# Rebalancing the tail of the recurrent mixer across the Scalar, Vector and Pool engines: first output-projection weight split, scan inputs, gating order

A Trainium2 kernel in raw Bass, reviewed for correctness before it was run.

## The reference

~~~python
import jax, jax.numpy as jnp
from jax import lax
import numpy as np
D_MODEL = 1024
BATCH = 1
SEQ = 256
DEPTH = 2
GRID_W = 64
N_META = 16
HEAD_DIM = 64
N_Q_HEADS = D_MODEL // HEAD_DIM
N_KV_HEADS = 4
GROUP = N_Q_HEADS // N_KV_HEADS
QKV_WIDTH = (N_Q_HEADS + 2 * N_KV_HEADS) * HEAD_DIM
Q_BLOCK = 128
ROPE_AXIS = HEAD_DIM // 2
ROPE_THETA = 10000.0
D_RNN = D_MODEL
N_RG_BLOCKS = 4
RG_BW = D_RNN // N_RG_BLOCKS
CONV_W = 4
CONV_LEFT = 2
RG_C = 8.0
D_FF = 2816
N_ATTN = (DEPTH + 1) // 2
N_REC = DEPTH // 2
NORM_EPS = 1e-6
kernel_name = "hybrid_gqa_rglru_macaron_encoder"
def rms_norm(x, g):
    xf = x.astype(jnp.float32)
    y = xf * lax.rsqrt(jnp.mean(xf * xf, axis=-1, keepdims=True) + NORM_EPS)
    return (y * g.astype(jnp.float32)).astype(x.dtype)
def swiglu(x, w_in, w_out):
    h = x @ w_in
    return (jax.nn.silu(h[..., :D_FF]) * h[..., D_FF:]) @ w_out
def axial_rope_tables(n_tok):
    rows = n_tok // GRID_W
    row = jnp.repeat(jnp.arange(rows, dtype=jnp.float32), GRID_W)
    col = jnp.tile(jnp.arange(GRID_W, dtype=jnp.float32), rows)
    zeros = jnp.zeros((N_META,), jnp.float32)
    row = jnp.concatenate([zeros, row])
    col = jnp.concatenate([zeros, col])
    inv = 1.0 / (ROPE_THETA ** (jnp.arange(0, ROPE_AXIS, 2, dtype=jnp.float32) / ROPE_AXIS))
    theta = jnp.concatenate([row[:, None] * inv, col[:, None] * inv], axis=-1)
    return jnp.cos(theta), jnp.sin(theta)
def apply_rope(x, cos, sin):
    shape = (1, cos.shape[0]) + (1,) * (x.ndim - 3) + (ROPE_AXIS,)
    c = cos.reshape(shape).astype(x.dtype)
    s = sin.reshape(shape).astype(x.dtype)
    x1, x2 = x[..., :ROPE_AXIS], x[..., ROPE_AXIS:]
    return jnp.concatenate([x1 * c - x2 * s, x1 * s + x2 * c], axis=-1)
def attention_mixer(x, w_qkv, q_gain, k_gain, w_o, cos, sin):
    B, L, _ = x.shape
    qkv = x @ w_qkv
    q = qkv[..., :N_Q_HEADS * HEAD_DIM].reshape(B, L, N_KV_HEADS, GROUP, HEAD_DIM)
    k = qkv[..., N_Q_HEADS * HEAD_DIM:(N_Q_HEADS + N_KV_HEADS) * HEAD_DIM].reshape(B, L, N_KV_HEADS, HEAD_DIM)
    v = qkv[..., (N_Q_HEADS + N_KV_HEADS) * HEAD_DIM:].reshape(B, L, N_KV_HEADS, HEAD_DIM)
    q = apply_rope(rms_norm(q, q_gain), cos, sin) * (HEAD_DIM ** -0.5)
    k = apply_rope(rms_norm(k, k_gain), cos, sin)
    def attend(qb):
        s = jnp.einsum('bqhgd,bkhd->bhgqk', qb, k).astype(jnp.float32)
        p = jax.nn.softmax(s, axis=-1).astype(v.dtype)
        return jnp.einsum('bhgqk,bkhd->bqhgd', p, v)
    o_meta = attend(q[:, :N_META])
    n_real = L - N_META
    n_blk = n_real // Q_BLOCK
    qr = q[:, N_META:].reshape(B, n_blk, Q_BLOCK, N_KV_HEADS, GROUP, HEAD_DIM).swapaxes(0, 1)
    o_real = lax.map(attend, qr).swapaxes(0, 1).reshape(B, n_real, N_KV_HEADS, GROUP, HEAD_DIM)
    o = jnp.concatenate([o_meta, o_real], axis=1).reshape(B, L, N_Q_HEADS * HEAD_DIM)
    return o @ w_o
def _lin_combine(left, right):
    a1, b1 = left
    a2, b2 = right
    return a1 * a2, a2 * b1 + b2
def recurrent_mixer(x, w_in, conv_w, conv_b, gate_w, gate_b, lam, w_out):
    B, L, _ = x.shape
    u = x @ w_in
    gate = jax.nn.gelu(u[..., :D_RNN])
    xr = u[..., D_RNN:]
    xp = jnp.pad(xr, ((0, 0), (CONV_LEFT, CONV_W - 1 - CONV_LEFT), (0, 0)))
    xc = conv_b + sum(xp[:, j:j + L] * conv_w[j] for j in range(CONV_W))
    xb = xc.reshape(B, L, N_RG_BLOCKS, RG_BW)
    g = jnp.einsum('blhi,dghij->dgblhj', xb, gate_w).reshape(2, 2, B, L, D_RNN)
    g = jax.nn.sigmoid((g + gate_b[:, :, None, None, :]).astype(jnp.float32))
    r, i = g[:, 0], g[:, 1]
    log_a = -RG_C * r * jax.nn.softplus(-lam.astype(jnp.float32))[:, None, None, :]
    a = jnp.exp(log_a)
    b = jnp.sqrt(-jnp.expm1(2.0 * log_a)) * i * xc.astype(jnp.float32)[None]
    _, h_f = lax.associative_scan(_lin_combine, (a[0], b[0]), axis=1)
    _, h_b = lax.associative_scan(_lin_combine, (a[1], b[1]), axis=1, reverse=True)
    y = (h_f + h_b).astype(x.dtype) * gate
    return y @ w_out
def setup_inputs(seed: int = 0) -> dict:
    key = jax.random.key(seed)
    ks = jax.random.split(key, 20)
    nrm = lambda k, shape, fan_in: jax.random.normal(k, shape, jnp.float32) * (fan_in ** -0.5)
    a0 = jax.random.uniform(ks[14], (N_REC, 2, D_RNN), jnp.float32, 0.9, 0.999)
    return {
        "x": jax.random.normal(ks[0], (BATCH, SEQ, D_MODEL), jnp.float32),
        "meta_tokens": jax.random.normal(ks[1], (N_META, D_MODEL), jnp.float32),
        "norm_gains": 1.0 + 0.05 * jax.random.normal(ks[2], (DEPTH, 6, D_MODEL), jnp.float32),
        "ffn_w_in": nrm(ks[3], (DEPTH, 2, D_MODEL, 2 * D_FF), D_MODEL),
        "ffn_w_out": nrm(ks[4], (DEPTH, 2, D_FF, D_MODEL), D_FF),
        "attn_w_qkv": nrm(ks[5], (N_ATTN, D_MODEL, QKV_WIDTH), D_MODEL),
        "attn_q_gain": 1.0 + 0.05 * jax.random.normal(ks[6], (N_ATTN, HEAD_DIM), jnp.float32),
        "attn_k_gain": 1.0 + 0.05 * jax.random.normal(ks[7], (N_ATTN, HEAD_DIM), jnp.float32),
        "attn_w_o": nrm(ks[8], (N_ATTN, N_Q_HEADS * HEAD_DIM, D_MODEL), N_Q_HEADS * HEAD_DIM),
        "rec_w_in": nrm(ks[9], (N_REC, D_MODEL, 2 * D_RNN), D_MODEL),
        "rec_conv_w": nrm(ks[10], (N_REC, CONV_W, D_RNN), CONV_W),
        "rec_conv_b": 0.01 * jax.random.normal(ks[11], (N_REC, D_RNN), jnp.float32),
        "rec_gate_w": nrm(ks[12], (N_REC, 2, 2, N_RG_BLOCKS, RG_BW, RG_BW), RG_BW),
        "rec_gate_b": 0.01 * jax.random.normal(ks[13], (N_REC, 2, 2, D_RNN), jnp.float32),
        "rec_lambda": jnp.log(a0) - jnp.log1p(-a0),
        "rec_w_out": nrm(ks[15], (N_REC, D_RNN, D_MODEL), D_RNN),
    }
def reference(x, meta_tokens, norm_gains, ffn_w_in, ffn_w_out, attn_w_qkv, attn_q_gain,
              attn_k_gain, attn_w_o, rec_w_in, rec_conv_w, rec_conv_b, rec_gate_w,
              rec_gate_b, rec_lambda, rec_w_out):
    B, n_tok, _ = x.shape
    h = jnp.concatenate([jnp.broadcast_to(meta_tokens.astype(x.dtype)[None], (B, N_META, D_MODEL)), x], axis=1)
    cos, sin = axial_rope_tables(n_tok)
    for layer in range(DEPTH):
        g = norm_gains[layer]
        h = h + 0.5 * rms_norm(swiglu(rms_norm(h, g[0]), ffn_w_in[layer, 0], ffn_w_out[layer, 0]), g[1])
        hn = rms_norm(h, g[2])
        if layer % 2 == 0:
            j = layer // 2
            m = attention_mixer(hn, attn_w_qkv[j], attn_q_gain[j], attn_k_gain[j], attn_w_o[j], cos, sin)
        else:
            j = layer // 2
            m = recurrent_mixer(hn, rec_w_in[j], rec_conv_w[j], rec_conv_b[j], rec_gate_w[j],
                                rec_gate_b[j], rec_lambda[j], rec_w_out[j])
        h = h + rms_norm(m, g[3])
        h = h + 0.5 * rms_norm(swiglu(rms_norm(h, g[4]), ffn_w_in[layer, 1], ffn_w_out[layer, 1]), g[5])
    return h[:, N_META:]
_drawn_inputs = setup_inputs
def setup_inputs(seed=0):
    import zlib
    import numpy as np
    out = dict(_drawn_inputs(seed))
    spreads = {}
    factors = {'rec_conv_b': 4.296, 'rec_gate_b': 34.252}
    for name, (base, spread) in spreads.items():
        noise = np.random.default_rng([zlib.crc32(name.encode()), seed]).standard_normal(out[name].shape)
        drawn = base * np.exp(spread * noise) if base else spread * noise
        out[name] = __import__('jax').numpy.asarray(drawn.astype(out[name].dtype))
    for name, factor in factors.items():
        out[name] = (out[name] * factor).astype(out[name].dtype)
    return out
~~~

## The kernel before

This version passed the check below.

Parts that the change does not touch are left out, as marked.

~~~python
from contextlib import ExitStack
import numpy as np
import concourse.bass as bass
from concourse import mybir
ALU = mybir.AluOpType
ACT = mybir.ActivationFunctionType
F32 = mybir.dt.float32
F32R = mybir.dt.float32r
AX_X = mybir.AxisListType.X
P = 128
D = 1024
KC = D // P
SEQ = 256
META = 16
L = SEQ + META
FF = 2816
FC = FF // P
HD = 64
NKV = 4
GROUP = 4
QT_N = D // P
KT_N = NKV * HD // P
QKT = KT_N + QT_N
CONVW = 4
CONVL = 2
NB = 4
GRID_W = 64
THETA = 10000.0
EPS = 1e-6
WEIGHT_SLOTS = 4
UNIT_TILES = 16
OUT_K = (6, 6, 5, 5)
TOK = [(0, P), (P, P), (2 * P, L - 2 * P)]
KT = 96
KTOK = [0, KT, L - KT]
OVERLAP = 2 * KT - KTOK[2]
FFN_IN_UNITS = FC
FFN_OUT_UNITS = 4 * len(OUT_K)
FFN_UNITS = FFN_IN_UNITS + FFN_OUT_UNITS
U_QKV = FFN_UNITS
U_WO = U_QKV + 6
U_FFN = [0, U_WO + 4, U_WO + 4 + FFN_UNITS, 0]
U_REC = U_FFN[2] + FFN_UNITS
REC_ORDER = ["x0", "x1", "e0", "g0", "g1", "x2", "x3", "e1", "g2", "g3", "e2", "e3"]
U_ROUT = U_REC + len(REC_ORDER)
U_FFN[3] = U_ROUT + 4
UNITS = U_FFN[3] + FFN_UNITS
GAIN = lambda layer, i, c: (layer * 6 + i) * KC + c
V_CONVW, V_CONVB, V_GATEB, V_LAM, V_QG, V_KG = 0, 32, 40, 72, 88, 89
VB = 90
C_ID, C_ONES, C_BONES, C_ROT, C_COS, C_SIN = 0, P, P + 1, P + 3, 2 * P + 3, 2 * P + 3 + L
C_N = 2 * P + 3 + 2 * L
NPROJ = 6
TILES_S = 9
# ... lines 55 to 77 left out
def build(nc, x, meta, gains, ffn_in, ffn_out, w_qkv, q_gain, k_gain, w_o, rec_in, conv_w, conv_b,
          gate_w, gate_b, lam, rec_out, consts, out):
    ctx = ExitStack()
    with ctx:
        def sb(name, shape, dt=F32):
            return ctx.enter_context(nc.sbuf_tensor(name, shape, dt))
        def sem(name):
            return ctx.enter_context(nc.semaphore(name))
        h = sb("h", [P, KC, L])
        xh, xl = sb("xh", [P, KC, L], F32R), sb("xl", [P, KC, L], F32R)
        raw = sb("raw", [P, WEIGHT_SLOTS, UNIT_TILES * P])
        wh = sb("wh", [P, WEIGHT_SLOTS, UNIT_TILES * P], F32R)
        wl = sb("wl", [P, WEIGHT_SLOTS, UNIT_TILES * P], F32R)
        mg = sb("mg", [P, KC, L])
# ... lines 92 to 115 left out
        with nc.sbuf_tensor("ah", [P, FC, L], F32R) as ah, nc.sbuf_tensor("al", [P, FC, L], F32R) as al:
            pass
        with nc.sbuf_tensor("tok_in", [P, 3, D], F32) as tok_in, nc.sbuf_tensor("vrow", [96, 2, P], F32) as vrow, \
                nc.sbuf_tensor("tok_out", [P, 2, D], F32) as tok_out:
            pass
        with nc.sbuf_tensor("qt", [P, QT_N, L], F32) as qt, nc.sbuf_tensor("kd", [P, NKV, L], F32) as kd, \
                nc.sbuf_tensor("vt", [KT, 3, NKV * HD], F32) as vt, nc.sbuf_tensor("pt", [KT, 2, 3, GROUP, L], F32) as pt:
            pass
        with nc.sbuf_tensor("xch", [P, 2, 2, L], F32R) as xch, nc.sbuf_tensor("xcl", [P, 2, 2, L], F32R) as xcl, \
                nc.sbuf_tensor("xc", [P, 2, 2, L], F32) as xc, nc.sbuf_tensor("gr", [P, 2, 2, 2, L], F32) as gr, \
                nc.sbuf_tensor("gi", [P, 2, 2, 2, L], F32) as gi, nc.sbuf_tensor("gw", [P, 2, 2, 2, L], F32) as gw, \
                nc.sbuf_tensor("gm", [P, 2, 2, 2, L], F32) as gm:
            pass
        ctx.enter_context(nc.sbuf_tensor("region", [P, 2 * FC * L], F32))
        bank = [ctx.enter_context(nc.psum_tensor(f"bank{i}", [P, 512], F32)) for i in range(8)]
        SUM_POST, SUM_PRE = bank[6], bank[7]
        SC = 384
        QSUM, ROTB, QSCALE = bank[5], bank[6], bank[7]
        S_BANK = (bank[0], bank[1], bank[6], bank[7])
# ... lines 135 to 138 left out
        cos = cst[:, C_COS:C_COS + L]
        sin = cst[:, C_SIN:C_SIN + L]
        qp, qs, qn, qc = tmp[:, 0:2, :], tmp[:, 2:4, :], tmp[:, 4:6, :], tmp[:, 6:8, :]
        gp, sl, up, aa = qp, qs, qn, qc
        ys = tmp
        s_in, s_vec = sem("gains_landed"), sem("vectors_landed")
        table_loaded, warm_set = sem("table_loaded"), sem("warm_set")
        s_rope = sem("rotary_tables_landed")
        s_xin = sem("tokens_landed")
        landed = [sem(f"landed{i}") for i in range(WEIGHT_SLOTS)]
        wh_ready, w_ready, out_unit_used = sem("wh_ready"), sem("w_ready"), sem("out_unit_used")
        vecs_t, x_trans = sem("vecs_transposed"), sem("x_transposed")
        lam_a, lam_v = sem("lambda_act"), sem("lambda_dve")
        h_ready, xh_ready, x_ready = sem("h_ready"), sem("xh_ready"), sem("x_ready")
        hsq_ready, hacc_step, pre_sum, pre_root, rc_ready, r_spread, r_ready = (sem(n) for n in (
            "hsq_ready", "hacc_step", "pre_sum", "pre_root", "rc_ready", "r_spread", "r_ready"))
        gu_done, gate_scaled, silu_done, up_scaled, a_full, ah_ready, a_ready = (sem(n) for n in (
            "gu_done", "gate_scaled", "silu_done", "up_scaled", "a_full", "ah_ready", "a_ready"))
        proj_done, sq_ready, mg_ready, acc_step, post_sum, post_root, rt_ready, rt_spread, mg_scaled = (sem(n) for n in (
            "proj_done", "sq_ready", "mg_ready", "acc_step", "post_sum", "post_root", "rt_ready", "rt_spread", "mg_scaled"))
        qk_done, q_squared, q_gained, q_sum, q_step, q_root, q_rot, q_cos, q_sin, q_roped, q_spread, q_final = (sem(n) for n in (
            "qk_done", "q_squared", "q_gained", "q_sum", "q_step", "q_root", "q_rot", "q_cos", "q_sin", "q_roped", "q_spread", "q_final"))
        v_done, rsq_ready, v_ready, k_dup = (sem(n) for n in ("v_done", "rsq_ready", "v_ready", "k_dup"))
        s_done, nmax_ready, p_exp, p_inv, p_norm, t_done, pt_even, pt_odd, pv_done, oh_ready, o_ready = (sem(n) for n in (
            "s_done", "nmax_ready", "p_exp", "p_inv", "p_norm", "t_done", "pt_even", "pt_odd", "pv_done", "oh_ready", "o_ready"))
        xr_done, pad_zero, xr_scaled, conv_step, xch_ready, xcl_ready = (sem(n) for n in (
            "xr_done", "pad_zero", "xr_scaled", "conv_step", "xch_ready", "xcl_ready"))
        g_done, sig_done, exp_done, tanh_done, rec_step, root_done, ix_done, b_done, scan_done, ysum_done = (sem(n) for n in (
            "g_done", "sig_done", "exp_done", "tanh_done", "rec_step", "root_done", "ix_done", "b_done", "scan_done", "ysum_done"))
        e_done, e_scaled, gelu_done, y_full, yh_ready, y_ready = (sem(n) for n in (
            "e_done", "e_scaled", "gelu_done", "y_full", "yh_ready", "y_ready"))
        out_t, s_out = sem("out_transposed"), sem("out_stored")
        out_copied = [sem("out_copied0"), sem("out_copied1")]
        vec_ready = sem("vec_ready")
        landed_at, count = [], [0] * WEIGHT_SLOTS
        for u in range(UNITS):
            gates = U_REC <= u < U_ROUT and REC_ORDER[u - U_REC][0] == "g"
            count[u % WEIGHT_SLOTS] += 64 if gates else 16
            landed_at.append(count[u % WEIGHT_SLOTS])
        def slot(u):
            return u % WEIGHT_SLOTS
        def y_part(high, c):
            if c < 4:
                return (xch if high else xcl)[:, c // 2, c % 2, :]
            return (xh if high else xl)[:, c, :]
        FFN_OF_PROJ = {0: 0, 2: 1, 3: 2, 5: 3}
        X_OF_FFN = (0, 2, 3, 5)
        PRE_GAIN = [(0, 0), (0, 2), (0, 4), (1, 0), (1, 2), (1, 4)]
        POST_GAIN = [(0, 1), (0, 3), (0, 5), (1, 1), (1, 3), (1, 5)]
        PROJ_BANKS = {n: ((4, 5), (0, 1), (0, 1), (2, 3)) if n in FFN_OF_PROJ else ((0, 1), (2, 3), (4, 5), (0, 1)) for n in range(NPROJ)}
        PROJ_T0 = [META if n >= 4 else 0 for n in range(NPROJ)]
        FFN_T0 = [0, 0, 0, META]
        ACC = 8
        def turned_tile(a):
            j, t = divmod(a, TILES_S)
            src = bank[2 + a % 2][0:KT, 0:3 * P]
            if t == 0:
                return pt[:, j % 2, :, :, 2 * P:L], src.rearrange("p (c g q) -> p c g q", c=3, g=GROUP)[:, :, :, 16:32]
            g, half = divmod(t - 1, 2)
            return pt[:, j % 2, :, g, P * half:P * half + P], src.rearrange("p (c q) -> p c q", c=3)
        def ffn_banks(m):
            return {0: (0, 1), 1: (2, 3), 2: (4, 5)}.get(m, (2, 3) if m % 2 == 0 else (0, 1))
        REC_BANKS = {"x0": bank[0:2], "x1": bank[2:4], "e0": bank[4:6], "x2": bank[2:4], "x3": bank[4:6],
                     "e1": bank[2:4], "e2": bank[4:6], "e3": bank[2:4]}
        GATE_BANKS = (bank[0], bank[1], bank[6], bank[7])
        block = ctx.enter_context(nc.Block())
        @block.sync
        def _(sp):
            def load(u, it, kn, src):
                if u >= WEIGHT_SLOTS:
                    sp.wait_ge(w_ready, u - WEIGHT_SLOTS + 1 + WEIGHT_SLOTS * it)
                dst = raw[:, slot(u), 0:kn * 256].rearrange("p (k c) -> p k c", k=kn)
                sp.dma_start(dst, src).then_inc(landed[slot(u)], 16)
            def ffn(n):
                u0 = U_FFN[n]
# ... lines 214 to 253 left out
            for j, what in enumerate(REC_ORDER):
                n, u = int(what[1]), U_REC + j
                if what[0] == "g":
                    sp.wait_ge(w_ready, u - WEIGHT_SLOTS + 1)
                    dst = raw[:, slot(u), :].rearrange("p (g k c) -> p g k c", g=4, k=2)
                    for g in range(4):
                        sp.dma_start(dst[:, g], gate_w[g // 2, g % 2, n].rearrange("(k p) c -> p k c", p=P)).then_inc(landed[slot(u)], 16)
                else:
                    c0 = (D if what[0] == "x" else 0) + 256 * n
                    load(u, 0, KC, v[:, :, c0:c0 + 256])
            v = rec_out.rearrange("(k p) c -> p k c", p=P)
            for j in range(4):
                load(U_ROUT + j, 0, KC, v[:, :, 256 * j:256 * j + 256])
            ffn(3)
            for t in range(2):
# ... lines 269 to 272 left out
        def _(pe):
            def product(dst, u, tile, mh, ml, first, last):
                a = wh[:, slot(u), tile * P:(tile + 1) * P]
                b = wl[:, slot(u), tile * P:(tile + 1) * P]
                pe.matmul(dst, b, mh, start=first, stop=False)
                pe.matmul(dst, a, ml, start=False, stop=False)
# ... lines 279 to 385 left out
            def attention():
                pe.wait_ge(w_ready, U_QKV + 2)
                for k in range(KC):
# ... lines 389 to 393 left out
                    for c, a in enumerate(KTOK):
                        dst = bank[2 + c][0:KT, 0:NKV * HD]
                        wv_h = wh[:, slot(U_QKV + 1), k * 256:(k + 1) * 256]
                        wv_l = wl[:, slot(U_QKV + 1), k * 256:(k + 1) * 256]
                        pe.matmul(dst, xl[:, k, a:a + KT], wv_h, start=k == 0, stop=False)
                        pe.matmul(dst, xh[:, k, a:a + KT], wv_l, start=False, stop=False)
# ... lines 400 to 494 left out
            def recurrent():
# ... lines 496 to 507 left out
                for j, what in enumerate(REC_ORDER[2:], 2):
                    n, u = int(what[1]), U_REC + j
                    pe.wait_ge(w_ready, u + 1)
                    if what[0] == "g":
                        pe.wait_ge(xcl_ready, 2 * n + 2)
                        for o in range(8 * n, 8 * n + 8):
# ... lines 514 to 516 left out
                            for k in range(2):
                                last = product(GATE_BANKS[o % 4][:, 0:L], u, (g * 2 + k) * 2 + m,
                                               xch[:, n % 2, k, :], xcl[:, n % 2, k, :], k == 0, k == 1)
                            last.then_inc(g_done, 1)
                    else:
                        x_part = what[0] == "x"
# ... lines 523 to 548 left out
            recurrent()
            projection(4, U_ROUT, y_ready, 2, y_part)
            ffn(3)
            for c in range(KC):
# ... lines 553 to 559 left out
        def _(act):
            def high(u, it, kn=KC, freed=None):
                act.wait_ge(landed[slot(u)], landed_at[u] + 16 * it)
                if freed is not None:
                    act.wait_ge(*freed)
                act.activation(wh[:, slot(u), 0:kn * 256], raw[:, slot(u), 0:kn * 256], ACT.Copy).then_inc(wh_ready, 1)
            def x_high(n, c):
                t0 = PROJ_T0[n - 1] if n else 0
# ... lines 568 to 729 left out
            def recurrent():
                def split_next(what):
                    n = int(what[1])
                    used = {"x": (xr_done, 2 * n + 2), "g": (g_done, 8 * n + 8), "e": (e_done, 2 * n + 2)}[what[0]]
                    high(U_REC + REC_ORDER.index(what) + WEIGHT_SLOTS, 0, KC, used)
                def conv_high(n):
                    for i in range(2):
                        m = 2 * n + i
                        act.wait_ge(conv_step, 2 * CONVW * n + 2 * CONVW - 1 + i)
                        if n >= 2:
                            act.wait_ge(g_done, 8 * n - 8)
                        act.activation(xch[:, n % 2, i, :], xc[:, n % 2, i, :], ACT.Copy).then_inc(xch_ready, 1)
                def gates(n, d):
                    for o in range(8 * n + 4 * d, 8 * n + 4 * d + 4):
                        g, i = o % 8 // 2, o % 2
                        act.wait_ge(g_done, o + 1)
                        if n >= 2 and o % 8 == 0:
                            act.wait_ge(scan_done, 4 * n - 4)
                        dst = (gr, gi)[g % 2][:, n % 2, d, i, :]
                        v = V_GATEB + g * KC + 2 * n + i
                        act.activation(dst, GATE_BANKS[o % 4][:, 0:L], ACT.Sigmoid, bias=vec_b[:, v:v + 1]).then_inc(sig_done, 1)
                def exponents(n, d):
                    act.wait_ge(sig_done, 8 * n + 4 * d + 4)
                    for i in range(2):
                        act.activation(gw[:, n % 2, d, i, :], gr[:, n % 2, d, i, :], ACT.Exp,
                                       scale=c8[:, d, 2 * n + i:2 * n + i + 1]).then_inc(exp_done, 1)
                def tangents(n, d):
# ... lines 757 to 760 left out
                def input_scale(n, d):
                    act.wait_ge(rec_step, 6 * n + 3 * d + 2)
                    act.activation(gw[:, n % 2, d], gw[:, n % 2, d], ACT.Sqrt, scale=-1.0).then_inc(root_done, 1)
                def gelu(n):
                    act.wait_ge(e_scaled, 2 * n + 2)
# ... lines 766 to 773 left out
                high(U_REC + 3, 0)
                conv_high(0)
                split_next("x0")
                conv_high(1)
                gates(0, 0)
                split_next("x1")
                gates(0, 1)
                split_next("e0")
                split_next("g0")
                gates(1, 0)
                gates(1, 1)
                split_next("g1")
                for n in range(2):
                    for d in range(2):
                        exponents(n, d)
                        tangents(n, d)
                conv_high(2)
                split_next("x2")
                load_table(ACT.Sqrt)
                input_scale(0, 0)
                input_scale(0, 1)
                input_scale(1, 0)
                input_scale(1, 1)
                load_table(ACT.Sigmoid)
                gates(2, 0)
                conv_high(3)
                gates(2, 1)
                split_next("x3")
                gates(3, 0)
                split_next("e1")
                gates(3, 1)
                for n in (2, 3):
                    for d in range(2):
                        exponents(n, d)
                split_next("g2")
                gelu(0)
                gelu(1)
                for n in (2, 3):
                    for d in range(2):
                        tangents(n, d)
                gelu(2)
                gelu(3)
                load_table(ACT.Sqrt)
                for n in (2, 3):
                    for d in range(2):
                        input_scale(n, d)
                y_high(0)
                y_high(1)
                act.wait_ge(e_done, KC)
                y_high(2)
                y_high(3)
                split_next("g3")
                split_next("e2")
                split_next("e3")
            act.dma_start(cst[:, 0:C_ROT], consts[:, 0:C_ROT]).then_inc(s_in, 16)
            act.dma_start(tok_in[0:META, 0, :], meta).then_inc(s_xin, 16)
            act.dma_start(tok_in[0:L - 2 * P, 2, :], x[2 * P - META:SEQ, :]).then_inc(s_xin, 16)
            act.wait_ge(vec_ready, 2)
            act.wait_ge(warm_set, 1)
            for c in range(KC):
                x_high(0, c)
            high(0, 0)
            high(1, 0)
            for c in range(KC):
                h_square(0, c)
            high(2, 0)
            high(3, 0)
            ffn(0, True)
            make_x(1)
            high(U_FFN[0] + FFN_UNITS + 3, 0)
            attention()
            projection(1, U_WO)
            make_x(2)
            high(U_WO + 3 + 4, 0)
            ffn(1, True)
            make_x(3)
            high(U_FFN[1] + FFN_UNITS + 3, 0)
            ffn(2, True)
            make_x(4)
            recurrent()
            projection(4, U_ROUT)
            make_x(5)
            high(U_ROUT + 3 + 4, 0)
            ffn(3, None)
            for i in range(2):
                act.wait_ge(out_t, 2 * i + 2)
                act.activation(tok_out[:, 1, 512 * i:512 * i + 512], bank[2 + i][:, :], ACT.Copy).then_inc(out_copied[1], 1)
        @block.vector
        def _(dve):
            def low(u, it, kn=KC):
                dve.wait_ge(wh_ready, u + 1 + WEIGHT_SLOTS * it)
                w = raw[:, slot(u), 0:kn * 256]
                dve.tensor_tensor(wl[:, slot(u), 0:kn * 256], w, wh[:, slot(u), 0:kn * 256].bitcast(F32), ALU.subtract).then_inc(w_ready, 1)
            def low_x(n, c):
                t0 = PROJ_T0[n - 1] if n else 0
# ... lines 869 to 900 left out
            def ffn(n, after):
# ... lines 902 to 930 left out
                def pair(p, it=0):
# ... lines 932 to 935 left out
                    for j in range(2):
                        out_unit = 2 * p + j + 4 - FFN_IN_UNITS
                        low(u0 + 2 * p + j + 4, it, OUT_K[out_unit] if out_unit >= 0 else KC)
                scaled(0)
                scaled(1)
                low(u0 + 4, 0)
                hidden(0)
                hidden(1)
                tile_low(0)
                tile_low(1)
                low(u0 + 5, 0)
                pair(1)
                with dve.Fori(0, 3) as it:
# ... lines 949 to 953 left out
                def next_unit(g, j, it):
                    if g < 3:
                        low(u0 + FFN_IN_UNITS + 4 * g + j + 4, it, OUT_K[j])
                    elif after is not None:
                        low(u0 + FFN_UNITS + j, 0)
                def group(g, it=0):
                    for j in range(3):
# ... lines 961 to 973 left out
            def projection(pj, u0):
                for g in range(4):
                    if g < 3:
                        add_squares(pj, 2 * g)
                        add_squares(pj, 2 * g + 1)
                        low(u0 + g + 4, 0)
                residual(pj)
            def attention():
# ... lines 982 to 1012 left out
                dve.wait_ge(rsq_ready, 1)
                low(U_QKV + 4, 0)
                low(U_QKV + 5, 0)
                head_root_in(0)
                times_sin(0)
                for t in range(KT_N, QKT):
# ... lines 1019 to 1022 left out
                    if t % 2:
                        low(U_QKV + 2 + (t - KT_N) // 2 + 4, 0)
                head_factor(QKT - 2)
                head_root_in(QKT - 1)
# ... lines 1027 to 1061 left out
            def recurrent():
                def x_scaled(n):
                    for i in range(2):
# ... lines 1065 to 1068 left out
                        dve.tensor_tensor(pad[:, i, CONVL:CONVL + L], REC_BANKS["x%d" % n][i][:, 0:L], r[:, :], ALU.mult).then_inc(xr_scaled, 1)
                def e_part(n):
                    for i in range(2):
                        m, t = 2 * n + i, slice(PROJ_T0[4], L)
                        dve.wait_ge(e_done, m + 1)
                        dve.tensor_tensor(mg[:, m, t], REC_BANKS["e%d" % n][i][:, t], r[:, t], ALU.mult).then_inc(e_scaled, 1)
                def split_next(what):
                    low(U_REC + REC_ORDER.index(what) + WEIGHT_SLOTS, 0)
                def conv(n):
                    dve.wait_ge(xr_scaled, 2 * n + 2)
                    if n >= 2:
                        dve.wait_ge(ix_done, 2 * n - 2)
                    for tap in range(CONVW):
                        for i in range(2):
                            m = 2 * n + i
                            v = V_CONVW + tap * KC + m
                            if tap == 0:
                                dve.tensor_scalar(xc[:, n % 2, i, :], pad[:, i, 0:L], vec_b[:, v:v + 1],
                                                  vec_b[:, V_CONVB + m:V_CONVB + m + 1], ALU.mult, ALU.add).then_inc(conv_step, 1)
                            else:
                                dve.wait_ge(conv_step, 2 * (CONVW * n + tap) + i - 1)
                                dve.scalar_tensor_tensor(xc[:, n % 2, i, :], pad[:, i, tap:tap + L], vec_b[:, v:v + 1], xc[:, n % 2, i, :],
                                                         ALU.mult, ALU.add).then_inc(conv_step, 1)
                flat = "p m l -> p (m l)"
                def decay(n, d):
                    fr, fw, fm = (v[:, n % 2, d].rearrange(flat) for v in (gr, gw, gm))
                    dve.wait_ge(tanh_done, 4 * n + 2 * d + 2)
                    if n >= 2:
                        dve.wait_ge(ysum_done, n - 1)
                    dve.scalar_tensor_tensor(fm, fw, 1.0, fr, ALU.add, ALU.mult).then_inc(rec_step, 1)
                    dve.wait_ge(rec_step, 6 * n + 3 * d + 1)
                    dve.scalar_tensor_tensor(fw, fm, 2.0, fm, ALU.subtract, ALU.mult).then_inc(rec_step, 1)
                    dve.tensor_scalar(fr, fm, -1.0, 1.0, ALU.mult, ALU.add).then_inc(rec_step, 1)
                def scans(n, d):
                    dve.wait_ge(b_done, 2 * n + d + 1)
                    for i in range(2):
                        a_, b_, o_ = (v[:, n % 2, d, i, :] for v in (gr, gi, gm))
                        if d:
                            a_, b_, o_ = a_[:, ::-1], b_[:, ::-1], o_[:, ::-1]
                        dve.tensor_tensor_scan(o_, a_, b_, 0.0, ALU.mult, ALU.add).then_inc(scan_done, 1)
                def y_low(n):
                    dve.wait_ge(yh_ready, n + 1)
                    s, t = slice(2 * n, 2 * n + 2), slice(PROJ_T0[4], L)
                    y_h, y_l = (xch[:, n, :, t], xcl[:, n, :, t]) if n < 2 else (xh[:, s, t], xl[:, s, t])
                    dve.tensor_tensor(y_l, ys[:, s, t], y_h.bitcast(F32), ALU.subtract).then_inc(y_ready, 1)
                r_of_h(4)
                x_scaled(0)
                conv(0)
                low(U_REC + 3, 0)
                x_scaled(1)
                conv(1)
                split_next("x0")
                e_part(0)
                split_next("x1")
                split_next("e0")
                split_next("g0")
                split_next("g1")
                x_scaled(2)
                conv(2)
                decay(0, 0)
                decay(0, 1)
                decay(1, 0)
                decay(1, 1)
                split_next("x2")
                scans(0, 0)
                scans(0, 1)
                x_scaled(3)
                conv(3)
                scans(1, 0)
                scans(1, 1)
                e_part(1)
                split_next("x3")
                split_next("e1")
                split_next("g2")
                e_part(2)
                decay(2, 0)
                decay(2, 1)
                e_part(3)
                decay(3, 0)
                decay(3, 1)
                last = NB - 1
                for d in range(2):
                    dve.wait_ge(root_done, 2 * last + d + 1)
                    dve.wait_ge(ix_done, 2 * last + d + 1)
                    dve.wait_ge(b_done, 2 * last)
                    fi, fw = gi[:, last % 2, d].rearrange(flat), gw[:, last % 2, d].rearrange(flat)
                    dve.tensor_tensor(fi, fi, fw, ALU.mult).then_inc(b_done, 1)
                for n in (2, 3):
                    for d in range(2):
                        scans(n, d)
                dve.wait_ge(scan_done, 4 * NB)
                dve.wait_ge(ysum_done, last)
                s, t = slice(2 * last, 2 * last + 2), slice(PROJ_T0[4], L)
                dve.tensor_tensor(ys[:, s, :], gm[:, last % 2, 0], gm[:, last % 2, 1], ALU.add).then_inc(ysum_done, 1)
                y_low(0)
                y_low(1)
                dve.wait_ge(ysum_done, NB)
                dve.wait_ge(gelu_done, NB)
                dve.wait_ge(y_full, last)
                dve.tensor_tensor(ys[:, s, t], ys[:, s, t], mg[:, s, t], ALU.mult).then_inc(y_full, 1)
                y_low(2)
                y_low(3)
                split_next("g3")
                split_next("e2")
                split_next("e3")
            def softplus():
                steps = [0]
                def link(ins):
                    steps[0] += 1
                    ins.then_inc(lam_v, 1)
                    dve.wait_ge(lam_v, steps[0])
                e, w, z, zz, p, m0 = (small[:, i, :] for i in (1, 2, 3, 4, 5, 6))
                dve.wait_ge(lam_a, 2)
                link(dve.tensor_scalar(w, e, 2.0, None, ALU.add))
                link(dve.reciprocal(w, w))
                link(dve.tensor_tensor(z, e, w, ALU.mult))
                link(dve.tensor_tensor(zz, z, z, ALU.mult))
                link(dve.tensor_scalar(p, zz, 1.0 / 15, None, ALU.mult))
                for k in (13, 11, 9, 7, 5, 3):
                    link(dve.scalar_tensor_tensor(p, p, 1.0 / k, zz, ALU.add, ALU.mult))
                link(dve.scalar_tensor_tensor(p, p, 1.0, z, ALU.add, ALU.mult))
                link(dve.tensor_scalar(m0, vec_b[:, V_LAM:V_QG], -1.0, 0.0, ALU.mult, ALU.max))
                link(dve.scalar_tensor_tensor(m0, p, 2.0, m0, ALU.mult, ALU.add))
                link(dve.tensor_scalar(c4[:, :, :].rearrange("p d c -> p (d c)"), m0, 4.0, None, ALU.mult))
                link(dve.tensor_scalar(c8[:, :, :].rearrange("p d c -> p (d c)"), m0, -8.0, None, ALU.mult))
                link(dve.tensor_scalar(qg[:, 0:1], vec_b[:, V_QG:V_QG + 1], HD ** -0.5, None, ALU.mult))
                link(dve.tensor_copy(qg[:, 1:2], vec_b[:, V_KG:V_KG + 1]))
            dve.memset(warm[:, :], 1.0).then_inc(warm_set, 1)
            dve.memset(acc[:, :], 0.0).then_inc(acc_step, 2)
            dve.memset(pad[:, :, :], 0.0).then_inc(pad_zero, 1)
# ... lines 1199 to 1208 left out
            for u in range(WEIGHT_SLOTS):
                low(u, 0)
            ffn(0, True)
            low(U_FFN[0] + FFN_UNITS + 3, 0)
            attention()
            projection(1, U_WO)
            low(U_WO + 3 + 4, 0)
            ffn(1, True)
            low(U_FFN[1] + FFN_UNITS + 3, 0)
            ffn(2, True)
            dve.memset(pad[:, :, 0:CONVL], 0.0).then_inc(pad_zero, 1)
            dve.memset(pad[:, :, CONVL + L:], 0.0).then_inc(pad_zero, 1)
            recurrent()
            projection(4, U_ROUT)
            low(U_ROUT + 3 + 4, 0)
            ffn(3, None)
            for i in range(2):
# ... lines 1226 to 1228 left out
        def _(pool):
            def sum_squares(n):
                t0 = PROJ_T0[n - 1] if n else 0
                if n:
                    pool.wait_ge(pre_sum, n)
                for c in range(KC):
                    pool.wait_ge(hsq_ready, 8 * n + c + 1)
                    if c == 0:
                        pool.tensor_copy(hacc[:, t0:L], sqh[:, 0, t0:L]).then_inc(hacc_step, 1)
                    else:
                        pool.wait_ge(hacc_step, 8 * n + c)
                        pool.tensor_tensor(hacc[:, t0:L], hacc[:, t0:L], sqh[:, c % 2, t0:L], ALU.add).then_inc(hacc_step, 1)
            def rotary():
                def times_cos(t):
                    pool.wait_ge(q_gained, t + 1)
                    if t >= 2:
                        pool.wait_ge(q_roped, t - 1)
                    pool.tensor_tensor(qc[:, t % 2, :], qp[:, t % 2, :], cos, ALU.mult).then_inc(q_cos, 1)
                def roped(t):
                    pool.wait_ge(q_sin, t + 1)
                    pool.wait_ge(q_cos, t + 1)
                    if t >= 2:
                        pool.wait_ge(q_final, t - 1)
                    pool.tensor_tensor(qn[:, t % 2, :], qc[:, t % 2, :], pad[:, t % 2, 0:L], ALU.add).then_inc(q_roped, 1)
                pool.wait_ge(s_rope, 16)
                times_cos(0)
                for t in range(1, QKT):
                    times_cos(t)
                    roped(t - 1)
                    if t == KT_N + 1:
                        pool.wait_ge(q_final, KT_N)
                        pool.dma_start(kd[HD:P, 0:NKV:2, :], kd[0:HD, 0:NKV:2, :]).then_inc(k_dup, 16)
                        pool.dma_start(kd[0:HD, 1:NKV:2, :], kd[HD:P, 1:NKV:2, :]).then_inc(k_dup, 16)
                roped(QKT - 1)
            def recurrent():
                def conv_low(n):
                    for i in range(2):
                        pool.wait_ge(xch_ready, 2 * n + i + 1)
                        pool.tensor_tensor(xcl[:, n % 2, i, :], xc[:, n % 2, i, :], xch[:, n % 2, i, :].bitcast(F32),
                                           ALU.subtract).then_inc(xcl_ready, 1)
                def gated_input(n):
                    for d in range(2):
                        pool.wait_ge(sig_done, 8 * n + 4 * d + 4)
                        pool.tensor_tensor(gi[:, n % 2, d], gi[:, n % 2, d], xc[:, n % 2], ALU.mult).then_inc(ix_done, 1)
                def scan_input(n):
                    for d in range(2):
                        pool.wait_ge(root_done, 2 * n + d + 1)
                        pool.wait_ge(ix_done, 2 * n + d + 1)
                        pool.tensor_tensor(gi[:, n % 2, d], gi[:, n % 2, d], gw[:, n % 2, d], ALU.mult).then_inc(b_done, 1)
                def y_sum(n):
                    pool.wait_ge(scan_done, 4 * n + 4)
                    pool.tensor_tensor(ys[:, 2 * n:2 * n + 2, :], gm[:, n % 2, 0], gm[:, n % 2, 1], ALU.add).then_inc(ysum_done, 1)
                def y_gated(n):
                    pool.wait_ge(gelu_done, n + 1)
                    pool.wait_ge(ysum_done, n + 1)
                    s, t = slice(2 * n, 2 * n + 2), slice(PROJ_T0[4], L)
                    pool.tensor_tensor(ys[:, s, t], ys[:, s, t], mg[:, s, t], ALU.mult).then_inc(y_full, 1)
                conv_low(0)
                conv_low(1)
                gated_input(0)
                gated_input(1)
                conv_low(2)
                scan_input(0)
                scan_input(1)
                conv_low(3)
                y_sum(0)
                y_sum(1)
                gated_input(2)
                gated_input(3)
                y_gated(0)
                y_gated(1)
                scan_input(2)
                y_sum(2)
                y_gated(2)
            sum_squares(0)
            sum_squares(1)
            rotary()
            sum_squares(2)
            sum_squares(3)
            sum_squares(4)
            recurrent()
            sum_squares(5)
_INS = ["x", "meta_tokens", "norm_gains", "ffn_w_in", "ffn_w_out", "attn_w_qkv", "attn_q_gain", "attn_k_gain",
        "attn_w_o", "rec_w_in", "rec_conv_w", "rec_conv_b", "rec_gate_w", "rec_gate_b", "rec_lambda", "rec_w_out"]
_LAYERED = _INS[5:]
_OUT = (1, SEQ, D)
def kernel(**inputs):
    import concourse.bacc as _bacc
    from concourse.bass_utils import run_bass_kernel_spmd as _run
    nc = _bacc.Bacc("TRN2", target_bir_lowering=False, num_devices=1)
    arrays, args = {}, []
    for name in _INS:
        a = np.ascontiguousarray(inputs[name])
        arrays[f"in_{name}"] = a
        ap = nc.dram_tensor(f"in_{name}", a.shape, mybir.dt.from_np(a.dtype), kind="ExternalInput").ap()
        args.append(ap[0] if name == "x" or name in _LAYERED else ap)
    arrays["in_consts"] = shape_constants()
    args.append(nc.dram_tensor("in_consts", (P, C_N), F32, kind="ExternalInput").ap())
    out = nc.dram_tensor("out_0", _OUT, F32, kind="ExternalOutput").ap()
    build(nc, *args, out[0])
    r = _run(nc, [arrays], core_ids=[0])
    return r.results[0]["out_0"]
~~~

## The change

The change shortens the end of the recurrent mixer by moving work off the busiest engine at each point. The Vector engine now makes both halves of the first output-projection weight unit, so the Scalar engine reaches its gelu and tanh work sooner. The Vector engine also forms the scan inputs for three of the last four block-direction pairs, each directly ahead of its scan. Pool forms the fourth under a new semaphore `last_b_done`, and the first two low parts of y move up to fill the wait.

~~~diff
--- before.py
+++ after.py
@@ -169,8 +169,9 @@
             "e_done", "e_scaled", "gelu_done", "y_full", "yh_ready", "y_ready"))
         out_t, s_out = sem("out_transposed"), sem("out_stored")
         out_copied = [sem("out_copied0"), sem("out_copied1")]
         vec_ready = sem("vec_ready")
+        last_b_done = sem("last_b_done")
         landed_at, count = [], [0] * WEIGHT_SLOTS
         for u in range(UNITS):
             gates = U_REC <= u < U_ROUT and REC_ORDER[u - U_REC][0] == "g"
             count[u % WEIGHT_SLOTS] += 64 if gates else 16
@@ -804,9 +805,8 @@
                 gates(3, 1)
                 for n in (2, 3):
                     for d in range(2):
                         exponents(n, d)
-                split_next("g2")
                 gelu(0)
                 gelu(1)
                 for n in (2, 3):
                     for d in range(2):
@@ -821,8 +821,9 @@
                 y_high(1)
                 act.wait_ge(e_done, KC)
                 y_high(2)
                 y_high(3)
+                act.wait_ge(wh_ready, U_ROUT + 1)
                 split_next("g3")
                 split_next("e2")
                 split_next("e3")
             act.dma_start(cst[:, 0:C_ROT], consts[:, 0:C_ROT]).then_inc(s_in, 16)
@@ -1099,9 +1100,10 @@
                     dve.wait_ge(rec_step, 6 * n + 3 * d + 1)
                     dve.scalar_tensor_tensor(fw, fm, 2.0, fm, ALU.subtract, ALU.mult).then_inc(rec_step, 1)
                     dve.tensor_scalar(fr, fm, -1.0, 1.0, ALU.mult, ALU.add).then_inc(rec_step, 1)
                 def scans(n, d):
-                    dve.wait_ge(b_done, 2 * n + d + 1)
+                    if (n, d) != (NB - 1, 1):
+                        dve.wait_ge(b_done, 2 * n + d + 1)
                     for i in range(2):
                         a_, b_, o_ = (v[:, n % 2, d, i, :] for v in (gr, gi, gm))
                         if d:
                             a_, b_, o_ = a_[:, ::-1], b_[:, ::-1], o_[:, ::-1]
@@ -1138,31 +1140,34 @@
                 scans(1, 1)
                 e_part(1)
                 split_next("x3")
                 split_next("e1")
-                split_next("g2")
+                dve.wait_ge(wh_ready, U_ROUT)
+                dve.wait_ge(landed[slot(U_ROUT)], landed_at[U_ROUT])
+                dve.wait_ge(g_done, 8 * 2 + 8)
+                dve.tensor_copy(wh[:, slot(U_ROUT), :], raw[:, slot(U_ROUT), :]).then_inc(wh_ready, 1)
+                low(U_ROUT, 0)
                 e_part(2)
                 decay(2, 0)
+                e_part(3)
                 decay(2, 1)
-                e_part(3)
                 decay(3, 0)
                 decay(3, 1)
+                for n, d in ((2, 0), (2, 1), (3, 0)):
+                    dve.wait_ge(root_done, 2 * n + d + 1)
+                    dve.wait_ge(ix_done, 2 * n + d + 1)
+                    fi, fw = gi[:, n % 2, d].rearrange(flat), gw[:, n % 2, d].rearrange(flat)
+                    dve.tensor_tensor(fi, fi, fw, ALU.mult).then_inc(b_done, 1)
+                    scans(n, d)
+                y_low(0)
+                y_low(1)
+                dve.wait_ge(last_b_done, 1)
+                scans(3, 1)
                 last = NB - 1
-                for d in range(2):
-                    dve.wait_ge(root_done, 2 * last + d + 1)
-                    dve.wait_ge(ix_done, 2 * last + d + 1)
-                    dve.wait_ge(b_done, 2 * last)
-                    fi, fw = gi[:, last % 2, d].rearrange(flat), gw[:, last % 2, d].rearrange(flat)
-                    dve.tensor_tensor(fi, fi, fw, ALU.mult).then_inc(b_done, 1)
-                for n in (2, 3):
-                    for d in range(2):
-                        scans(n, d)
                 dve.wait_ge(scan_done, 4 * NB)
                 dve.wait_ge(ysum_done, last)
                 s, t = slice(2 * last, 2 * last + 2), slice(PROJ_T0[4], L)
                 dve.tensor_tensor(ys[:, s, :], gm[:, last % 2, 0], gm[:, last % 2, 1], ALU.add).then_inc(ysum_done, 1)
-                y_low(0)
-                y_low(1)
                 dve.wait_ge(ysum_done, NB)
                 dve.wait_ge(gelu_done, NB)
                 dve.wait_ge(y_full, last)
                 dve.tensor_tensor(ys[:, s, t], ys[:, s, t], mg[:, s, t], ALU.mult).then_inc(y_full, 1)
@@ -1296,9 +1301,10 @@
                 gated_input(2)
                 gated_input(3)
                 y_gated(0)
                 y_gated(1)
-                scan_input(2)
+                pool.wait_ge(root_done, 2 * NB)
+                pool.tensor_tensor(gi[:, 1, 1], gi[:, 1, 1], gw[:, 1, 1], ALU.mult).then_inc(last_b_done, 1)
                 y_sum(2)
                 y_gated(2)
             sum_squares(0)
             sum_squares(1)
~~~

## The check

The check is the build for the chip, then a run in the instruction-level simulator with its race detector on. The run must end, and the outputs must be finite and agree with the reference within bounds. The ways it can end:

A. it passes
B. a data race: two accesses to the same memory (SBUF, PSUM or DRAM) that nothing orders, a PSUM bank conflict among them
C. a semaphore race: a wait that different increments can meet, or an increment or clear that is not ordered with a wait and can change what the wait sees
D. deadlock or hang: instructions wait on each other for ever, whether the build finds the cycle, the simulator stops, or the run times out
E. NaN or inf turns up in an output or on the way
F. wrong values: finite, but they differ from the reference by more than the check allows
G. a read of memory that was never written or still holds another tile's data, or an access out of bounds
H. the build refuses the kernel: no space, an operand or instruction that the hardware rules do not allow, or a check of the builder such as low-precision accumulation
I. the chip stops the program with an error

## The review, before the run

**Weight unit U_ROUT (unit 136, slot 0).** `split_next("g2")` addressed U_REC + 8 + 4 = 136, so the replaced unit is the right one.
- DVE waits `wh_ready` 136, `landed[slot(U_ROUT)]`, and `g_done` 24. The last is the same release value ACT used for g2.
- PE's g2 reads of `wh` and `wl` slot 0 are therefore finished before `tensor_copy` and `low` overwrite them.
- `raw` slot 0 is reloaded for unit 140 only at `w_ready` 137, after both DVE reads.
- The copy covers 2048 columns, equal to KC*256. It writes F32R, and `low` subtracts what was actually written.

**`wh_ready` with two producers.** ACT has made exactly 136 increments after `split_next("e1")`. DVE waits for 136 and then makes the 137th. ACT waits `U_ROUT + 1` before making the 138th. No wait can be met by a different increment.

**`b_done`.** Pool makes 4 increments, and `scans(1, 1)` on DVE waits for 4 before DVE adds its own. DVE then makes 5, 6 and 7, and `scans` waits for 5, 6 and 7. Value 8 is no longer made, and `scans(3, 1)` skips that wait. No visible code still needs 8.

**Deadlock.**
- `last_b_done` needs `root_done` 8, which needs `rec_step` 23. All decays precede that wait on DVE.
- `y_low(0)` and `y_low(1)` need `yh_ready` 1 and 2. Those come from `y_full` 1 and 2, which Pool makes before its new wait.
- `y_sum(2)` needs `scan_done` 12, which `scans(2, 1)` reaches.
- `e_part(3)` needs only PE work whose weights (unit 135) are already split. No cycle was found.

**Early `y_low`.** It writes `xcl[:, 0..1]`. ACT passed `g_done` 32 in `gates(3, 1)` before `y_high`, so `yh_ready` carries the end of PE's gate reads. `y_ready` counts and order are unchanged.

**DVE scan inputs.** For (2,0), (2,1) and (3,0), DVE waits both `root_done` and `ix_done` at 2n+d+1. It then waits on its own `b_done` before each scan. The earlier decay writes to `gr` are covered by those later self-waits, as engine order allowed before.

**Pool's last scan input: least trust.** The old `scan_input` waited for two things: `root_done` for `gw`, and `ix_done` for `gi`. The new code has only `pool.wait_ge(root_done, 2 * NB)`, followed by `pool.tensor_tensor(gi[:, 1, 1], gi[:, 1, 1], gw[:, 1, 1], ALU.mult)`.

`gi[:, 1, 1]` was last written by Pool's own `gated_input(3)`, d=1, which raises `ix_done` to 8. After the change nothing waits for `ix_done` 8; the highest wait is 7, on DVE.

Indirect orderings do not help:
- `root_done` 8 comes from ACT's `input_scale(3, 1)`, behind `rec_step` 23 from DVE's `decay(3, 1)`.
- Those decays wait on `tanh_done` and `ysum_done` 2, which precede `gated_input(3)` or do not depend on it.
- `y_gated(0)` and `y_gated(1)` wait for `gelu_done` 1, 2 and `ysum_done` 1, 2, also independent of that write.
- The `y_full` they raise is first consumed by `y_high`, after ACT has already issued `input_scale(3, 1)`.

The read-modify-write therefore rests on Pool program order alone. The Trainium skill's "GPSIMD Engine Reference" says completion gates only what waits on the instruction's semaphore and does not hold back the next Pool instruction.

The rest of the kernel waits on its own engine for such dependencies: `hacc_step` and, even with other operations in between, `q_cos`, `ysum_done` in `y_gated`, `conv_step`, `sig_done` in `exponents`. A detector that orders accesses by semaphores would report this pair. Each Q7 core rereads only its own partitions, and two Pool operations intervene, so the numbers would probably still be right. If the detector accepts Pool program order, the kernel passes.

**Numerics, shapes and build.** The arithmetic is unchanged, operand shapes match, `last` is defined before use, and one extra semaphore is affordable.

Chances: A 0.31, B 0.58, C 0.04, D 0.03, E 0.005, F 0.015, G 0.005, H 0.01, I 0.005.

Forecast: B

## The result

The version failed with a data race.

~~~text
RaceCondition: Single-core race (core 0)
READ(gi) without proper synchronization with prior op WRITE(gi) which is Pool instruction #89, but this READ is only synchronized with Pool instructions through #85.
Prior Instruction I-11673 :  PL TensorTensor wait:S[sig_done]>=32 out=[dt.float32@gi_set+1632:[[2176, 128], [1, 544]]] in=[dt.float32@gi_set+1632:[[2176, 128], [1, 544]], dt.float32@xc_set+544:[[1088, 128], [1, 544]]] op=AluOpType.mult  update:S[ix_done]++1
Current Instruction I-11681 :  PL TensorTensor wait:S[root_done]>=8 out=[dt.float32@gi_set+1632:[[2176, 128], [1, 544]]] in=[dt.float32@gi_set+1632:[[2176, 128], [1, 544]], dt.float32@gw_set+1632:[[2176, 128], [1, 544]]] op=AluOpType.mult  update:S[last_b_done]++1
~~~

## The repair

A later version passed the same check. Against the failing version:

~~~diff
--- before.py
+++ after.py
@@ -1297,18 +1297,19 @@
                 scan_input(1)
                 conv_low(3)
                 y_sum(0)
                 y_sum(1)
                 gated_input(2)
                 gated_input(3)
                 y_gated(0)
                 y_gated(1)
                 pool.wait_ge(root_done, 2 * NB)
+                pool.wait_ge(ix_done, 2 * NB)
                 pool.tensor_tensor(gi[:, 1, 1], gi[:, 1, 1], gw[:, 1, 1], ALU.mult).then_inc(last_b_done, 1)
                 y_sum(2)
                 y_gated(2)
             sum_squares(0)
             sum_squares(1)
             rotary()
             sum_squares(2)
             sum_squares(3)
             sum_squares(4)
~~~

## Why

The fault is in Pool's `recurrent`, at the two lines that replaced `scan_input(2)`:

`pool.wait_ge(root_done, 2 * NB)`
`pool.tensor_tensor(gi[:, 1, 1], gi[:, 1, 1], gw[:, 1, 1], ALU.mult).then_inc(last_b_done, 1)`

The product reads two operands that other instructions produce. `gw[:, 1, 1]` comes from the Scalar engine's square root, and `root_done` 8 covers it. `gi[:, 1, 1]` is the gated input, written last by Pool's own `gated_input(3)` with `d = 1`. `ix_done` signals that write, and the new code does not wait on `ix_done`.

The message identifies both instructions:

- The prior one waits `sig_done` >= 32, which is `8 * n + 4 * d + 4` for n = 3, d = 1. It updates `ix_done`.
- The offset 1632 is 3 * 544, the start of `gi[:, 1, 1]` with 2 * 272 elements per direction. `xc_set+544` is `xc[:, 1]`.
- The current one waits `root_done` >= 8 and updates `last_b_done`.
- The names differ by eight. That matches two `y_gated` calls of two waits and one operation each, then one wait and the product.

The message says the read is synchronized through Pool #85, while the write is #89. Counting back from `gated_input(3)`, d = 1, the four preceding Pool operations are `gated_input(3)` d = 0, `gated_input(2)` d = 1, `gated_input(2)` d = 0, and `y_sum(1)`. If the numbering is consecutive there, #85 is `y_sum(1)`.

The code agrees. `root_done` 8 comes from `input_scale(3, 1)`, which waits `rec_step` 23. That comes from `decay(3, 1)`, whose `dve.wait_ge(ysum_done, n - 1)` asks for `ysum_done` 2, raised by `y_sum(1)`. Pool's `y_gated(1)` also waits for `ysum_done` 2. Neither path passes through an `ix_done` increment made by `gated_input(2)` or `gated_input(3)`.

In the version before, this product ran on the Vector engine behind `dve.wait_ge(ix_done, 2 * last + d + 1)`, which is 8 for d = 1. When the product moved to Pool, the writer and the reader came to share an engine and that wait was lost. Only Pool program order was left, and the detector does not count it.

The repair is one line, `pool.wait_ge(ix_done, 2 * NB)`. All `ix_done` increments come from the four `gated_input` calls, two each, so 8 is reached only when the eighth has completed. That is the write the message names. All eight stand before the wait in Pool's order, so the wait cannot block on later work. It is a real completion wait and adds the missing order rather than hiding the report.

Every other part of the change is kept in the version that passed: the weight split on the Vector engine, the second producer of `wh_ready`, the three Vector products, the skipped `b_done` wait and the earlier `y_low` calls. None of them had to be altered to pass.

The evidence does not settle why the absolute instruction numbers are 85 and 89, since some waits may count as instructions. It also does not show whether the failing version would have computed right values, because the detector stopped it.

## On a chip

Harm is unlikely but not excluded, and no chip run is shown. The Trainium skill's "GPSIMD Engine Reference" reports stale reads when a Pool instruction reads partitions that a different Q7 core wrote in the preceding one. Here both instructions cover the same 128 partitions, so each core rereads its own share with two Pool operations between, and the page does not say whether a core's own write has always landed by then.

## The review in hindsight

The review named the fault, the two instructions and the letter. The deciding step was to ask which semaphore covers each operand of the relocated product: "The new code has only `pool.wait_ge(root_done, 2 * NB)`". It then checked that "After the change nothing waits for `ix_done` 8".

It also followed the indirect route through `root_done`, `rec_step`, `tanh_done` and `ysum_done` 2 and found that the route stops short of `gated_input(3)`. The tool's "only synchronized with Pool instructions through #85" fits that end point, four operations before the write.

It left 0.31 for a pass in case the detector accepts Pool program order. The kernel's own habit already pointed the other way. `y_gated` waits for `ysum_done`, and `sum_squares` waits for `hacc_step`, both raised by Pool itself, and the review cited both. The remaining doubt was about the detector's rule, which the printed code cannot prove.

## What to carry to other kernels

When an operation moves from one engine to another, list each operand and name the semaphore wait that covers its last write. A wait that looks redundant because producer and consumer now share an engine may still be needed: the race detector here did not accept Pool program order, even with two operations between. Trace the remaining waits back to the last instruction of the producing engine that they prove complete, and compare that point with the write in question.
